# A change to a kernel

A Trainium2 kernel in raw Bass. Each change is traced through the code before it is run; then its result is given, and at the end why.

## The inputs

From the reference program:

~~~python
D_MODEL = 1024
BATCH = 1
SEQ = 512
DEPTH = 1
HEAD_DIM = 64
A_HEADS = 6
A_BRANCHES = ((128, 1), (512, 4), (2048, 16))
B_HEADS = 4
B_KEY_DIM = 32
B_VAL_DIM = 64
B_GATE_RANK = 16
B_GATE_TAU = 16.0
B_CHUNK = 16
C_HEADS = 6
C_BLOCK = 256
C_TOPK = 3
C_QCHUNK = 16
REL_BUCKETS = 32
REL_MAX_DIST = 2048
D_FF = 4 * D_MODEL
EPS = 1e-6
NEG_INF = -1e30
A_WIDTH = A_HEADS * HEAD_DIM
B_QK = B_HEADS * B_KEY_DIM
B_WIDTH = B_HEADS * B_VAL_DIM
C_WIDTH = C_HEADS * HEAD_DIM
MIX_WIDTH = A_WIDTH + B_WIDTH + C_WIDTH
IN_SIZES = (A_WIDTH, A_WIDTH, A_WIDTH, B_QK, B_QK, B_WIDTH, B_WIDTH, B_GATE_RANK, C_WIDTH, C_WIDTH, C_WIDTH)
IN_WIDTH = sum(IN_SIZES)
DEPTH_2 = 2
GRID_W = 64
CTX_LEN = 256
MLA_HEADS = 8
QK_NOPE = 64
QK_ROPE = 32
V_HEAD = 64
Q_LORA = 384
KV_LORA = 256
AXIS_ROPE = QK_ROPE // 2
ROPE_BASE = 10000.0
Q_BLOCK = 128
FNET_GROUPS = 4
FNET_GROUP_W = 64
FNET_W = FNET_GROUPS * FNET_GROUP_W
HYENA_W = 256
HYENA_CONV = 3
FILTER_EMB = 33
FILTER_ORDER = 64
OFF_Q = 0
def setup_inputs(seed=0):
    out = dict(first_inputs(seed))
    for name, value in second_inputs(seed + 1).items():
        if name != "x":
            out[name + "_2"] = value
    return out
def setup_inputs(seed=0):
    import zlib
    import numpy as np
    out = dict(_drawn_inputs(seed))
    spreads = {}
    factors = {'norm1_w': 3.53,
     'gla_b_a': 3.81,
     'gla_norm_w': 8.0,
     'norm2_w': 3.112,
     'final_norm_w': 2.7,
     'ctx_2': 4.752,
     'norm1_g_2': 3.416,
     'q_norm_g_2': 8.0,
     'kv_norm_g_2': 8.0,
     'hy_conv_b_2': 8.0,
     'hy_b1_2': 7.602,
     'hy_freq_2': 8.0,
     'hy_b2_2': 5.654,
     'norm2_g_2': 4.334}
    for name, (base, spread) in spreads.items():
        noise = np.random.default_rng([zlib.crc32(name.encode()), seed]).standard_normal(out[name].shape)
        drawn = base * np.exp(spread * noise) if base else spread * noise
        out[name] = __import__('jax').numpy.asarray(drawn.astype(out[name].dtype))
    for name, factor in factors.items():
        out[name] = (out[name] * factor).astype(out[name].dtype)
    return out
~~~

## The kernel

This version passes the check below. Parts that the changes do not touch are left out, as marked.

~~~python
import math
from contextlib import ExitStack
import numpy as np
import concourse.bass as bass
from concourse import mybir
F32 = mybir.dt.float32
F32R = mybir.dt.float32r
ALU = mybir.AluOpType
ACT = mybir.ActivationFunctionType
AX = mybir.AxisListType
P = 128
D = 1024
KT = D // P
S = 512
SC = 256
T2 = S + SC
# ... lines 17 to 19 left out
B_HEADS, B_DK, B_DV, B_RANK, B_CHUNK, B_TAU = 4, 32, 64, 16, 16, 16.0
# ... lines 21 to 25 left out
MH = 8
NOPE, ROPE = 64, 32
QL, KVL = 384, 256
HY = 256
SLOT = 1024
# ... lines 31 to 36 left out
STRIP = 640
# ... lines 38 to 43 left out
def shape_constants():
# ... lines 45 to 47 left out
    c["row"] = np.tile(np.arange(11) == 5, (P, 1)).astype(f64)
    two = (np.arange(P)[:, None] // 32 % 2) == (np.arange(P)[None, :] // 64)
# ... lines 50 to 52 left out
    c["not_first"] = np.tile((np.arange(S) % B_CHUNK != 0).astype(f64), (P, 1))
# ... lines 54 to 57 left out
    log_a = np.where((dist >= 0) & (times > 0), np.log(np.maximum(times, 1)), NEG)
    c["log_reach"] = np.zeros((P, STRIP))
    c["log_reach"][:A_HEADS] = log_a
    c["log_reach"][A_HEADS:A_HEADS + C_HEADS] = np.where(dist >= 0, 0.0, NEG)
    inv = (np.float32(10000.0) ** (-np.arange(0, 16, 2, dtype=np.float32) / 16)).astype(np.float32)
    tok = np.arange(S)
# ... lines 64 to 80 stand in the diff
def sequence_tables():
    out = {}
    for L, name in ((S, "x"), (SC, "c")):
        t = np.arange(L)
        by_parity = np.concatenate([t[0::2], t[1::2]])
# ... lines 86 to 101 left out
        ang = (np.float32(2.0 * math.pi) * t.astype(np.float32)[:, None] / np.float32(L) * fr).astype(np.float32)
        z = np.concatenate([pos, np.cos(ang), -np.sin(ang)], 1)
        lo, hi = math.log(1e-2) / 1.5, math.log(1e-2) / 0.3
# ... lines 105 to 113 left out
    flat, at = [], {}
    for k, rows in out.items():
        at[k] = (len(flat), len(rows), rows[0].shape[1])
# ... lines 117 to 122 left out
    plan, at = {}, 0
# ... lines 124 to 131 left out
class Ledger:
    def __init__(self, nc, stack, known):
        self.nc, self.stack, self.known = nc, stack, known
        self.sems, self.counts, self.at = {}, {}, {}
    def sem(self, name):
        if name not in self.sems:
            self.sems[name] = self.stack.enter_context(self.nc.semaphore(name))
        return self.sems[name]
    def did(self, name, key):
        assert (name, key) not in self.at, (name, key)
        self.counts[name] = self.counts.get(name, 0) + 1
        self.at[name, key] = self.counts[name]
        return self.sem(name), 1
    def when(self, name, key):
        return self.sem(name), (self.known[name, key] if self.known else 1)
class Dmas:
    def __init__(self, sem):
        self.sem, self.total = sem, 0
    def did(self):
        self.total += 16
        return self.sem, 16
def build(nc, dr, out_t, plan, known):
    with ExitStack() as top:
        led = Ledger(nc, top, known)
        did, when = led.did, led.when
        base = nc.sbuf_base + 31 & ~31
        free_at = [base]
        def keep(name, shape, dtype=F32):
            at = free_at[0]
            free_at[0] = at + (4 * int(np.prod(shape[1:])) + 31 & ~31)
            return nc.alloc_sbuf_tensor_at(name, shape, dtype, offset=at)
        ring = keep("weight_ring", [P, RING, SLOT])
        WS = keep("weight_split", [P, SPLIT_RING, 2, SLOT], F32R)
        squares_at = free_at[0]
# ... lines 166 to 172 stand in the diff
        gain_12 = keep("gain_of_both_norms", [P, KT])
        rs = keep("row_stats", [P, 1])
        small = {name: keep("s_" + name, [P, cols]) for name, cols in (
# ... lines 176 to 178 left out
        def place(name, shape, offset, dtype=F32):
            assert arena + offset + 4 * int(np.prod(shape[1:])) <= nc.sbuf_usable_end, name
            return nc.alloc_sbuf_tensor_at(name, shape, dtype, offset=arena + offset)
# ... lines 182 to 186 left out
        bucket_of = place("c_bucket_of", [P, STRIP], 70656)
        log_reach = place("c_log_reach", [P, STRIP], 73216)
# ... lines 189 to 210 left out
        LAT = place("latents", [P, 5, T2], 0)
        KR = place("k_rope", [P, T2], 15360)
# ... lines 213 to 220 left out
        IN = [place("spectrum_in_" + n, [P, S // P, 512], 43040 + 8192 * i) for i, n in enumerate(("cos", "sin"))]
        FE = place("fourier_even", [P, 512], 59424)
        FA = place("fourier_mid", [P, T2 // P, 512], 61472)
        VH = place("v_heads", [P, 2, MH * 2 * DH], 73760, F32R)
        OC = place("spectrum_odd", [P, 2, 512], 18464)
        PW = place("spectrum_tmp", [P, 512], 22560)
# ... lines 227 to 232 stand in the diff
        mla_st = place("mla_stat", [P, 3, 4], 70688)
        mla_lo = place("mla_low_part", [P, 2, 2 * P], 70752)
        HS_T2 = place("mix_split_2", [P, KT, 2, T2], 0, F32R)[:, :, :, :].rearrange("p k a c -> p a k c")
        G2 = place("hidden_2", [P, 2, 2 * GROUP, T2], 49152, F32R)
        act_tmp_2 = place("hidden_tmp_2", [P, 2, T2], 98304)
# ... lines 238 to 241 left out
        psum = top.enter_context(nc.psum_tensor("psum", [P, 8, 512], F32))
# ... lines 243 to 260 left out
            return x[:, 0:NCHUNK * w].rearrange("p (c w) -> p c w", w=w)
        bank_of = {}
# ... lines 263 to 269 stand in the diff
        late_sem = [led.sem(f"late_ring_{i}") for i in range(3)]
        late_cond_sem = led.sem("late_cond")
        mod_cond = led.sem("mod_cond")
        cond_in_sem, cond_saved_sem = led.sem("cond_in"), led.sem("cond_saved")
        rows_sem = led.sem("bias_rows_saved")
# ... lines 275 to 280 stand in the diff
        def lo_of(j):
            return "split_lo_pool" if j % 3 == 2 else "split_lo_vec"
        FINAL = 3 * P
        def sum_rows(nt, c):
            return FU[0:nt, 0, 0:P] if c == FINAL else SQ[0:nt, 1, c:c + P]
        LAST_APART = {"n1", "n2", "n3", "n3g", "l0n2", "l1n1", "l1n2", "fin"}
        def ring_of(i, a=0, z=SLOT, rows=P):
            return ring[0:rows, i % RING, a:z]
# ... lines 289 to 396 left out
        def streams_of(l):
            return [(0, S, "x")] if l else [(0, S, "x"), (S, T2, "c")]
        def tensor_program(pe):
# ... lines 400 to 414 left out
            def use_load(name, index, width=SLOT, split=False):
                i = len(loads)
                load_at[name, index] = i
                if split:
                    split_at[i] = len(split_use)
                    split_use[split_at[i]] = None
                loads.append((name, index, width, split))
                return i
# ... lines 423 to 844 left out
            def mid(l):
# ... lines 846 to 946 left out
                def back(lo, hi, nm):
                    L = hi - lo
# ... lines 949 to 983 left out
            def attention_2(l):
                tag, RG = f"mla{l}", ranges_of(l)
# ... lines 986 to 1005 stand in the diff
                    for r, (lo, hi) in enumerate(XB):
                        b = take(1, "turn")
# ... lines 1008 to 1016 left out
                def logits(n):
                    u, i = items[n]
                    h, q0, nq, k0, w = units[u]
# ... lines 1020 to 1026 left out
                    nb = 1 if w <= 512 else 2
                    b = take(2, "logits")
                    bank_of[tag, "logits", n] = b
# ... lines 1030 to 1042 stand in the diff
                        freed[b + r] = [(tag + "_act", ("exp", n))]
                def turned(n):
                    u, i = items[n]
# ... lines 1046 to 1055 left out
                def values(hv):
                    u, n0 = halves[hv]
                    h, _, _, k0, w = units[u]
# ... lines 1059 to 1069 left out
                def out_pair():
                    out, tiles = f"out2_{l}", [(m, ("w_out2", (l, m))) for m in range(2)]
                    bs = [take(2, "logits") for _ in tiles]
# ... lines 1073 to 1075 left out
                    yield from product_as_made(out, tiles, HS_T2, RG, lambda i: ((f"mix2_{l}_act", ("hi", i)), mix2_lo(l, i)),
                                               lambda m, r: (out + "_vec", ("add", m, r)), bs, at, MIX2)
# ... lines 1078 to 1099 left out
            def block_2(l):
                RG = ranges_of(l)
# ... lines 1102 to 1121 left out
        def vector_program(ve):
# ... lines 1123 to 1141 left out
                ve.tensor_tensor(buf[:, 0, a:z], buf[:, 0, a:z], tmp[:, a:z], ALU.add).then_inc(*did(tag + "_vec", ("sum", n)))
# ... lines 1143 to 1165 left out
                            ve.tensor_tensor(lo, tmp, hi.bitcast(F32), ALU.subtract).then_inc(*did(tag + "_vec", ("lo", t, r)))
# ... lines 1167 to 1174 left out
                        ve.scalar_tensor_tensor(out=x[:, a:z], in0=x[:, a:z], scalar=gain(t), in1=bank(bank_of[tag, "spread"] + r, z - a),
                                                op0=ALU.mult, op1=ALU.mult).then_inc(*did(tag + "_vec", ("scaled", t, r)))
# ... lines 1177 to 1254 left out
                    ve.tensor_tensor_scan(Bc[:, :], C["not_first"][:, :], la[:, :], 0.0, ALU.mult, ALU.add).then_inc(*did("gla_vec", "b"))
# ... lines 1256 to 1336 left out
                ve.scalar_tensor_tensor(out=att_p[i][:, :], in0=bank(bank_of["att", "logits", n], w), scalar=DH ** -0.5,
                                        in1=ST[:, u % 2, 384 - i * P:384 - i * P + w], op0=ALU.mult, op1=ALU.add).then_inc(*did("att_vec", ("bias", n)))
# ... lines 1339 to 1350 left out
                ve.tensor_copy(prob_columns(u, i), bank(bank_of["att", "turn", n], (i + 1) * P).rearrange("p (t q) -> p t q", q=P)).then_inc(*did("att_vec", ("probT", n)))
# ... lines 1352 to 1357 left out
                ve.tensor_copy(mix_1((5 if g else 0) + h // 2)[r0:r0 + DH], two(psum[r0:r0 + DH, bank_of["att", "values", u], :])).then_inc(*did("att_vec", ("mix", u)))
# ... lines 1359 to 1370 left out
                def keep(i):
                    if IN1.index(i) % 2:
                        ve.wait_ge(*when("gemm", ("in1", i)))
                        for name, key in in1_home_free(i):
                            ve.wait_ge(*when(name, key))
                        ve.tensor_copy(*in1_kept(i, bank_of["in1", i])).then_inc(*did("in1_vec", ("keep", i)))
# ... lines 1377 to 1445 left out
                                ve.tensor_tensor(x, ps, x, ALU.add).then_inc(*did(tag + "_vec", ("add", m, r)))
# ... lines 1447 to 1450 left out
            def mlp(tag, w1, w2, HS, G, act_tmp, ranges, gate, work, sums, gained=None):
                hi = ranges[-1][1]
                for g in range(NGROUP + 1):
# ... lines 1454 to 1465 left out
                    if g > 0:
                        for m in range(0, KT, 2):
                            stage(*w2(g - 1, m // 2))
                            for i in range(2):
                                for r, (a, z) in enumerate(ranges):
# ... lines 1471 to 1474 left out
                                    x, ps = X[:, m + i, a:z], psum[:, bank_of[tag, "down", g - 1, m + i] + r, 0:z - a]
                                    if gate is None:
                                        ve.tensor_tensor(x, ps, x, ALU.add).then_inc(*did(tag + "_vec", ("down", g - 1, m + i, r)))
# ... lines 1478 to 1494 left out
            def between_blocks():
                ve.wait_ge(*when("n3_pe", "sums"))
                ps = psum[:, bank_of["n3", "sums"], :]
# ... lines 1498 to 1520 left out
                        ve.tensor_scalar(d, ps, vec(bias_name, 0, 64), vec(f"ffr_{l}", 0, 64), ALU.add, ALU.mult).then_inc(*did(tag + "_vec", ("sine", which)))
                        magic = 1.5 * 2 ** 23
                        ve.wait_ge(*when(tag + "_vec", ("sine", which)))
                        ve.tensor_scalar(n_, d, 1.0 / (2 * math.pi), magic, ALU.mult, ALU.add).then_inc(*did(tag + "_vec", ("turns", which)))
                        ve.wait_ge(*when(tag + "_vec", ("turns", which)))
                        ve.tensor_scalar(n_, n_, magic, None, ALU.subtract).then_inc(*did(tag + "_vec", ("whole", which)))
# ... lines 1527 to 1533 left out
                            ve.scalar_tensor_tensor(out=d, in0=n_, scalar=-c, in1=d, op0=ALU.mult, op1=ALU.add).then_inc(*did(tag + "_vec", ("less", which, i)))
                        ve.wait_ge(*when(tag + "_vec", ("less", which, 2)))
                        ve.tensor_scalar(d, d, 3.1415925, -3.1415925, ALU.min, ALU.max).then_inc(*did(tag + "_vec", ("angle", which)))
# ... lines 1537 to 1565 left out
                                ve.tensor_tensor(fh1[:, :], fh1[:, :], fraw[:, j, :], ALU.add).then_inc(*did(tag + "_vec", ("abs", t)))
# ... lines 1567 to 1570 left out
            def in_projection_2(l):
                RG, streams = ranges_of(l), streams_of(l)
# ... lines 1573 to 1578 left out
                def conv(i, j):
                    for r, (a, z) in enumerate(RG):
                        ps = psum[:, bank_of[tag, i] + r, 0:z - a]
# ... lines 1582 to 1587 left out
                def make_z(i):
                    ve.wait_ge(*when(tag + "_vec", ("after", 4 + i, len(RG) - 1)))
                    ve.tensor_tensor(U[:, 2 + i, 0:hi_all], U[:, 2 + i, 0:hi_all], U[:, 4 + i, 0:hi_all], ALU.mult).then_inc(*did(tag + "_vec", ("z", i)))
                def rope_key(i):
                    a, z = XB[0]
                    ps = psum[:, bank_of[tag, i], 0:z - a]
# ... lines 1594 to 1603 stand in the diff
                        conv(i, j)
                        return
                    if kind == "rope":
                        rope_key(i)
                        return
                    dst = LAT if kind == "latent" else FU
                    for r, (a, z) in enumerate(in2_span(l, i)):
                        if (i + r) % 2:
                            ve.wait_ge(*when("gemm", (tag, i)))
                            ve.tensor_copy(dst[:, j, a:z], psum[:, bank_of[tag, i] + r, 0:z - a]).then_inc(*did(tag + "_vec", ("keep", i, r)))
# ... lines 1614 to 1646 left out
            def mid(l):
                tag, in2 = f"mid{l}", f"in2_{l}"
                streams = streams_of(l)
                def halves(t):
                    up = FA[:, t + (2 if t < 4 else 1), :]
                    ps = bank(bank_of[tag, "mid", t])
                    ve.wait_ge(*when(tag + "_act", ("mid", t + (2 if t < 4 else 1))))
                    ve.wait_ge(*when(tag + "_pe", ("mid", t)))
                    ve.tensor_tensor(FA[:, t, :], ps, up, ALU.add).then_inc(*did(tag + "_vec", ("plus", t)))
                    ve.wait_ge(*when(tag + "_vec", ("plus", t)))
                    ve.tensor_tensor(up, ps, up, ALU.subtract).then_inc(*did(tag + "_vec", ("less", t)))
# ... lines 1658 to 1681 left out
                        ve.tensor_copy(IN[1][:, t, 0:HY], IN[0][:, t, 0:HY]).then_inc(*did(tag + "_vec", ("z_in", nm, t)))
                def combine(nm, f, cs):
                    ps, odd, x = bank(bank_of[tag, "spectrum", nm, f][cs]), OC[:, cs, :], spectrum(nm, f, cs)
# ... lines 1685 to 1691 left out
                    ve.tensor_tensor(x[:, 0, :], ps, odd, ALU.add).then_inc(*did(tag + "_vec", ("plus_odd", nm, f, cs)))
                    a, b = (ps, odd) if cs == 0 else (odd, ps)
                    ve.tensor_tensor(x[:, 1, :], a, b, ALU.subtract).then_inc(*did(tag + "_vec", ("less_odd", nm, f, cs)))
# ... lines 1695 to 1703 left out
                        ve.tensor_tensor(rr, re[:, :, 0:HY], re[:, :, HY:512], ALU.mult).then_inc(*did(tag + "_vec", ("y_rr", nm, f)))
                        combine(nm, f, 1)
                        ve.wait_ge(*when(tag + "_vec", ("less_odd", nm, f, 1)))
                        ve.tensor_tensor(ii, im[:, :, 0:HY], im[:, :, HY:512], ALU.mult).then_inc(*did(tag + "_vec", ("y_ii", nm, f)))
                        ve.tensor_tensor(ri, re[:, :, 0:HY], im[:, :, HY:512], ALU.mult).then_inc(*did(tag + "_vec", ("y_ri", nm, f)))
                        ve.wait_ge(*when(tag + "_vec", ("y_ii", nm, f)))
                        ve.tensor_tensor(rr, rr, ii, ALU.subtract).then_inc(*did(tag + "_vec", ("y_real", nm, f)))
                        ve.tensor_tensor(ir, im[:, :, 0:HY], re[:, :, HY:512], ALU.mult).then_inc(*did(tag + "_vec", ("y_ir", nm, f)))
# ... lines 1712 to 1718 left out
                        ve.tensor_tensor(Y[:, 2 * f, 0, :], rr[:, 0, :], rr[:, 1, :], ALU.add).then_inc(*did(tag + "_vec", ("y_plus", nm, f)))
                        ve.tensor_tensor(Y[:, 2 * f + 1, 0, :], rr[:, 0, :], rr[:, 1, :], ALU.subtract).then_inc(*did(tag + "_vec", ("y_re", nm, f)))
                        ve.wait_ge(*when(tag + "_vec", ("y_ir", nm, f)))
                        ve.tensor_tensor(ri, ri, ir, ALU.add).then_inc(*did(tag + "_vec", ("y_imag", nm, f)))
                        ve.wait_ge(*when(tag + "_vec", ("y_imag", nm, f)))
                        ve.tensor_tensor(Y[:, 2 * f, 1, :], ri[:, 0, :], ri[:, 1, :], ALU.subtract).then_inc(*did(tag + "_vec", ("y_less", nm, f)))
                        ve.tensor_tensor(Y[:, 2 * f + 1, 1, :], ri[:, 0, :], ri[:, 1, :], ALU.add).then_inc(*did(tag + "_vec", ("y_im", nm, f)))
                def back(si, lo, hi, nm):
                    L = hi - lo
# ... lines 1728 to 1733 left out
                    for ct in range(2):
# ... lines 1735 to 1741 left out
                        ve.tensor_tensor(H2[:, 6 + ct, lo:hi], U[:, ct, lo:hi], z, ALU.mult).then_inc(*did(tag + "_vec", ("hyena", nm, ct)))
# ... lines 1743 to 1757 left out
            def attention_2(l):
                tag, RG = f"mla{l}", ranges_of(l)
                units, items, halves = mla_units(l), mla_items(l), mla_halves(l)
# ... lines 1761 to 1783 stand in the diff
                        if h > 2:
                            ve.wait_ge(*when(tag + "_pe", ("logits", last_logits[h - 3])))
                        ve.tensor_copy(KH[0:64, h % 3, lo:hi], psum[0:64, bank_of[tag, "k", p, r], 0:hi - lo]).then_inc(*did(tag + "_vec", ("k", p, r)))
                        yield
                def feed(n):
                    u, i = items[n]
                    h, k0 = units[u][0], units[u][3]
# ... lines 1791 to 1799 left out
                def exps(n):
                    w, nb = units[items[n][0]][4], 1 if units[items[n][0]][4] <= 512 else 2
                    ve.wait_ge(*when(tag + "_pe", ("logits", n)))
                    if n > 2:
                        ve.wait_ge(*when(tag + "_act", ("prob", n - 3)))
                    ve.tensor_reduce(mla_st[:, n % 3, 0:1], bank(bank_of[tag, "logits", n], w, nb), AX.X, ALU.max, negate=True).then_inc(*did(tag + "_vec", ("max", n)))
# ... lines 1806 to 1839 left out
            def block_2(l):
                RG = ranges_of(l)
# ... lines 1842 to 1863 left out
        def scalar_program(ac):
# ... lines 1865 to 1885 left out
            def root(tag, nt, n, factor=1):
                ac.wait_ge(*when(tag + "_pe", "sums"))
                ac.activation(sum_rows(nt, 0), psum[0:nt, bank_of[tag, "sums"], 0:P], ACT.Sqrt, bias=vec("eps", 0 if factor == 1 else 1, nt),
                              scale=factor / n).then_inc(*did(tag + "_act", ("root", 0)))
# ... lines 1890 to 1978 left out
            def mixers():
# ... lines 1980 to 2003 left out
                def keep(i):
                    if IN1.index(i) % 2 == 0:
                        ac.wait_ge(*when("gemm", ("in1", i)))
                        for name, key in in1_home_free(i):
                            ac.wait_ge(*when(name, key))
                        ac.copy(*in1_kept(i, bank_of["in1", i])).then_inc(*did("in1_act", ("keep", i)))
# ... lines 2010 to 2062 left out
                split_mix_1(KT - 1)
            def split_mix(l, i):
                att, t, hi = f"mla{l}", MIX2[i], ranges_of(l)[-1][1]
# ... lines 2066 to 2072 stand in the diff
                if i == 6:
                    ac.wait_ge(*when(att + "_pe", ("turned", n, mla_turns(l, n)[-1][0])))
                if t < 4:
                    hv = max(v for v, (u, _) in enumerate(mla_halves(l)) if mla_units(l)[u][0] <= 2 * t + 1)
                    ac.wait_ge(*when(att + "_vec", ("mix", hv)))
                ac.copy(mix2_part(0, i, hi), H2[:, t, 0:hi]).then_inc(*did(f"mix2_{l}_act", ("hi", i)))
# ... lines 2079 to 2143 left out
            def filters(l):
                yield
                for si, (lo, hi, nm) in enumerate(streams_of(l)):
# ... lines 2147 to 2152 left out
                    for t0 in range(0, nt, 2):
                        for t in (t0, t0 + 1):
# ... lines 2155 to 2158 left out
                            else:
                                ac.wait_ge(*when(tag + "_pool", ("minus", t)))
# ... lines 2161 to 2163 left out
            def in_projection_2(l):
                RG = ranges_of(l)
# ... lines 2166 to 2170 left out
                def evac(i):
                    _, kind, j = IN2[i]
                    for r, (a, z) in enumerate(in2_span(l, i)):
                        ps = psum[:, bank_of[tag, i] + r, 0:z - a]
                        if kind == "conv":
                            ac.wait_ge(*when("gemm", (tag, i)))
                            ac.activation(U[:, j, a:z], ps, ACT.Identity, bias=vecs[:, cb + j:cb + j + 1],
                                          scale=vecs[:, cw + 6 + j:cw + 7 + j]).then_inc(*did(tag + "_act", ("conv", j, r)))
# ... lines 2179 to 2185 stand in the diff
                            ac.copy(dst[:, j, a:z], ps).then_inc(*did(tag + "_act", ("keep", i, r)))
                for i in range(2):
# ... lines 2188 to 2192 left out
                for i in range(2, 14):
# ... lines 2194 to 2196 left out
                    if i == 7:
                        ac.wait_ge(*when(tag + "_vec", "rope_key"))
# ... lines 2199 to 2204 left out
                    if i == 10:
                        ac.wait_ge(*when(f"qn{l}_vec", ("scaled", 2, len(RG) - 1)))
# ... lines 2207 to 2214 left out
            def mid(l):
# ... lines 2216 to 2235 left out
                def put_in(lo, hi, nm):
                    if nm == "c":
                        ac.wait_ge(*when("table", bank_of[tag, "spectrum_load", "x", 1]))
                    for t in range((hi - lo) // P):
                        ac.wait_ge(*when(tag + "_pe", ("z", nm, t)))
                        ac.copy(IN[0][:, t, 0:HY], psum[:, bank_of[tag, "z", nm, t], 0:HY]).then_inc(*did(tag + "_act", ("z_in", nm, t)))
                def multiply_spectra(lo, hi, nm):
                    for f in range(half_tiles(nm)):
                        for cs in range(2):
# ... lines 2245 to 2248 left out
                            ac.copy(OC[:, cs, :], bank(b)).then_inc(*did(tag + "_act", ("odd", nm, f, cs)))
# ... lines 2250 to 2261 left out
            def attention_2(l):
                tag, RG = f"mla{l}", ranges_of(l)
                units, items, halves = mla_units(l), mla_items(l), mla_halves(l)
                last_logits = {}
                for n, (u, i) in enumerate(items):
# ... lines 2267 to 2284 stand in the diff
                        ac.wait_ge(*when(tag + "_vec", ("k", p, r)))
                        if h > 2:
                            ac.wait_ge(*when(tag + "_pe", ("logits", last_logits[h - 3])))
                        ac.copy(KH[0:64, h % 3, lo:hi], psum[64:128, bank_of[tag, "k", p, r], 0:hi - lo]).then_inc(*did(tag + "_act", ("k", p, r)))
                        yield
                def feed(n):
                    u, i = items[n]
                    h, k0 = units[u][0], units[u][3]
# ... lines 2293 to 2343 left out
            def block_2(l):
                RG = ranges_of(l)
# ... lines 2346 to 2362 left out
        def gpsimd_program(po):
# ... lines 2364 to 2518 left out
            def mid(l):
                tag, in2 = f"mid{l}", f"in2_{l}"
                streams = streams_of(l)
                def put_in(lo, hi, nm):
# ... lines 2523 to 2527 left out
                    for t in (nt - 2, nt - 1):
                        po.wait_ge(*filter_saved(l, nm, t))
# ... lines 2530 to 2535 stand in the diff
                po.tensor_tensor(FA[:, 0, :], FA[:, 0, :], FA[:, 1, :], ALU.subtract).then_inc(*did(tag + "_pool", ("even", 1)))
                if l == 0:
                    put_in(*streams[1])
            def attention_2(l):
                tag, RG = f"mla{l}", ranges_of(l)
                units, items = mla_units(l), mla_items(l)
                last_logits = {}
# ... lines 2543 to 2553 stand in the diff
                for m in range(KT):
                    stage("w_out1", m)
                normed_split("n2", HS_T1, X1, None)
                mlp("mlp1", lambda f: ("w_ff1", f), lambda g, m: ("w_ff2", (g, m)), act_tmp_1, X1)
            def block_2(l):
# ... lines 2559 to 2564 stand in the diff
                split_mix(l)
                for m in range(KT):
                    stage("w_out2", (l, m))
                normed_split(tag, HS_T2, RG, 1)
                mlp(f"mlp2_{l}", lambda f: ("w_mlp1", (l, f)), lambda g, m: ("w_mlp2", (l, g, m)), act_tmp_2, RG)
# ... lines 2570 to 2572 left out
        def sync_program(sy):
            at = [0]
            def fill(upto):
                while at[0] <= upto and at[0] < len(loads):
# ... lines 2577 to 2579 left out
                    if i >= RING:
# ... lines 2581 to 2583 left out
                        else:
                            sy.wait_ge(*when(*done_with.get(i - RING, ("table", i - RING))))
                    src = dr[name][index % 1000] if name == "tables" else dr[name][index[0]] if name == "w_uv" else dr[name][index]
                    sy.dma_start(ring_of(i, 0, w), src if w == SLOT else src[:, 0:w]).then_inc(ring_sem[i % RING], 16)
# ... lines 2588 to 2651 left out
def tiles(w, cols):
    return slots_of(w[:, cols])
def lay_out(a):
# ... lines 2655 to 2660 left out
    AQ, AK, AV, BQ, BK, BV, BR, BA, CQ, CK, CV, _ = np.cumsum([0, 384, 384, 384, 128, 128, 256, 256, 16, 384, 384, 384])
# ... lines 2662 to 2673 left out
    swap = np.where(j % 16 < 8, j + 8, j - 8)
    w2 = a["w_in_2"]
    off_kr, off_f = QL + KVL, QL + KVL + ROPE
    st = [P * i for i in range(5)] + [off_f + P * i for i in range(8)]
    pad = np.zeros((D, 64), np.float32)
# ... lines 2679 to 2687 stand in the diff
    d["w_uk"] = np.stack([np.stack([tiles(ukv[l], nope(p)) for p in range(4)]) for l in range(2)])
    d["w_uv"] = np.stack([tiles(ukv[l], vals) for l in range(2)])
    d["w_out2"] = np.stack([np.stack([tiles(a["w_out_2"][l], c) for c in cols(KT)]) for l in range(2)])
    d["w_mlp1"] = np.stack([np.stack([tiles(a["w_mlp1_2"][l], c) for c in cols(FT)]) for l in range(2)])
    d["w_mlp2"] = np.stack([ff2(a["w_mlp2_2"][l]) for l in range(2)])
# ... lines 2693 to 2718 left out
def kernel(**inputs):
# ... lines 2720 to 2722 left out
    def blank():
        nc = bacc.Bacc("TRN2", target_bir_lowering=False, num_devices=1)
        dr = {n: nc.dram_tensor("in_" + n, a.shape, F32, kind="ExternalInput").ap() for n, a in arrays.items()}
        return nc, dr, nc.dram_tensor("out_t", (P, KT, S), F32, kind="ExternalOutput").ap()
    counted = build(*blank(), at, None)
    nc, dr, out_t = blank()
# ... lines 2729 to 2732 left out
~~~

## The check

Each version is built for the chip and then run in the instruction-level simulator with its race detector on. The run must end, and the outputs must be finite and agree with the reference within bounds. A version can fail by a data race, a semaphore race, a deadlock, NaN or inf, wrong values, a read of memory that it has not written, or a refusal by the build. The simulator fills memory that was never written with NaN and refuses most reads of bytes that still belong to an earlier tile.

## Change 1, to the kernel above

~~~diff
--- before.py
+++ after.py
@@ -64,17 +64,18 @@
     ang = np.concatenate([(tok // 64).astype(np.float32)[:, None] * inv, (tok % 64).astype(np.float32)[:, None] * inv], 1)
     j = np.arange(ROPE)
     which = j // 16 * 8 + j % 8
-    c["rope"] = np.zeros((P, S))
-    c["rope"][64:96] = np.cos(ang)[:, which].T
-    c["rope"][96:128] = (np.sin(ang)[:, which] * np.where(j % 16 < 8, -1.0, 1.0)).T
+    c["rope"] = np.tile(np.cos(ang)[:, which].T, (P // ROPE, 1))
+    c["rope_sin"] = np.tile(np.sin(ang)[:, which].T, (P // ROPE, 1))
+    first_half = np.where(np.arange(P) % 16 < 8, 1.0, -1.0)
+    c["sign"] = np.stack([-first_half, first_half], 1)
     g = np.arange(P)
     same = g[:, None] // 64 == g[None, :] // 64
     a = 2 * np.pi * ((g[:, None] % 64) * (g[None, :] % 64) % 64) / 64
     c["dft64"] = np.concatenate([np.cos(a) * same, np.sin(a) * same], 1)
     return {k: v.astype(np.float32) for k, v in c.items()}
-CONSTS = ["ident", "row", "spread", "mean64", "in_chunk", "not_first", "bucket_of", "log_reach", "rope", "dft64"]
+CONSTS = ["ident", "row", "spread", "mean64", "in_chunk", "not_first", "bucket_of", "log_reach", "rope", "rope_sin", "sign", "dft64"]
 CONST_W = {"ident": P, "row": 11, "spread": P, "mean64": P, "in_chunk": P // B_CHUNK, "not_first": S,
-           "bucket_of": STRIP, "log_reach": STRIP, "rope": S, "dft64": 2 * P}
+           "bucket_of": STRIP, "log_reach": STRIP, "rope": S, "rope_sin": S, "sign": 2, "dft64": 2 * P}
 def slots_of(table):
     k, m = table.shape
     return np.ascontiguousarray(table.reshape(k // P, P, m).transpose(1, 0, 2).reshape(P, -1))
@@ -166,7 +167,7 @@
         SQ = keep("squares", [P, 2, T2])
         SQF = keep("shifted", [P, T2])
         X = keep("residual", [P, KT, T2])
-        C = {n: keep("c_" + n, [P, CONST_W[n]]) for n in CONSTS if n not in ("bucket_of", "log_reach")}
+        C = {n: keep("c_" + n, [P, CONST_W[n]]) for n in CONSTS if n not in ("bucket_of", "log_reach", "rope_sin")}
         vecs = keep("vecs", [P, VECS])
         MOD = keep("modulation", [P, 2, 2, 48])
         GS = keep("gain_scale", [P, 2, 2, 2, KT])
@@ -227,6 +228,9 @@
         SP = place("spectrum", [P, 6, 512], 86240)
         Y = place("spectrum_product", [P, S // P, 2, HY], 61472)
         QH = place("q_heads", [P, 3, T2], 18464)
+        q_sin = place("rope_sin", [P, S], 81952)
+        k_sin = SQF[:, 0:S]
+        q_turn = SQ[:, 0, :]
         KH = place("k_heads", [P, 3, T2], 27680)
         mla_p = place("mla_prob", [P, 3, T2], 36896)
         mla_pt = place("mla_probT", [P, 2, 2, T2 // P, 2 * P], 46112, F32R)
@@ -263,7 +267,7 @@
         loads, load_at, split_at, split_use, done_with, next_split = [], {}, {}, {}, {}, {}
         inputs_first, inputs_rest, inputs_strips = (Dmas(led.sem("inputs_" + n)) for n in ("first", "rest", "strips"))
         inputs_context = Dmas(led.sem("inputs_context"))
-        FIRST, REST, THREE = 3 * 16, (5 + 6) * 16, 2 * 16
+        FIRST, REST, THREE = 3 * 16, (5 + 7) * 16, 2 * 16
         x_sem = [led.sem(f"x_{i}") for i in range(4)]
         ring_sem = [led.sem(f"ring_{i}") for i in range(RING)]
         mod_sem = [led.sem(f"mod_ring_{i}") for i in range(4)]
@@ -275,6 +279,7 @@
         strip_sem = [led.sem("strip_load_0"), led.sem("strip_load_1")]
         filter_sem = [led.sem("filter_saved_0"), led.sem("filter_saved_1")]
         filter_load_sem = led.sem("filter_load")
+        k_sin_sem, q_sin_sem = led.sem("k_sin_loaded"), led.sem("q_sin_loaded")
         stored_sem = led.sem("stored")
         def landed(i):
             return ring_sem[i % RING], 16 * (i // RING + 1)
@@ -986,20 +991,20 @@
                 units, items, halves = mla_units(l), mla_items(l), mla_halves(l)
                 pe.wait_ge(*when(f"mid{l}_vec", ("v", 5)))
                 def make_pair(p):
-                    i = use_load("w_uq", (l, p), 2 * 3 * P)
+                    i = use_load("w_uq", (l, p), (1 if p % 2 else 2) * 3 * P)
                     pe.wait_ge(*landed(i))
-                    for h in (2 * p, 2 * p + 1):
+                    for what in ("q",) if p % 2 else ("rope", "q"):
                         for r, (lo, hi) in enumerate(RG):
                             b = take(1, "turn")
-                            bank_of[tag, "q", h, r] = b
+                            bank_of[tag, what, p, r] = b
                             wait_bank(b)
+                            at = 3 if what == "rope" else 0
                             for k in range(3):
-                                m = pe.matmul(psum[:, b, 0:hi - lo], ring_of(i, ((h % 2) * 3 + k) * P, ((h % 2) * 3 + k + 1) * P),
-                                              LAT[:, k, lo:hi], start=k == 0, stop=k == 2)
-                            m.then_inc(*did(tag + "_pe", ("q", h, r)))
-                            freed[b] = [(tag + "_act", ("q", h, r))]
-                            if (h, r) == (2 * p + 1, len(RG) - 1):
-                                done_with[i] = (tag + "_pe", ("q", h, r))
+                                m = pe.matmul(psum[:, b, 0:hi - lo], ring_of(i, (at + k) * P, (at + k + 1) * P), LAT[:, k, lo:hi], start=k == 0, stop=k == 2)
+                            m.then_inc(*did(tag + "_pe", (what, p, r)))
+                            freed[b] = [(tag + "_vec", ("rope", p, r)) if what == "rope" else (tag + "_act", ("q", 2 * p + 1, r))]
+                            if what == "q" and r == len(RG) - 1:
+                                done_with[i] = (tag + "_pe", ("q", p, r))
                             yield
                     i = use_load("w_uk", (l, p), 2 * P)
                     pe.wait_ge(*landed(i))
@@ -1030,13 +1035,17 @@
                     wait_bank(*range(b, b + nb))
                     if i == 0:
                         pe.wait_ge(*when(tag + "_act", ("q", h, len(RG) - 1)))
+                        pe.wait_ge(*when(tag + "_vec", ("q_rope", h)))
                         pe.wait_ge(*when(tag + "_act", ("k", h // 2, 1)))
                         pe.wait_ge(*when(tag + "_vec", ("k", h // 2, 1)))
-                        pe.wait_ge(*when(tag + "_pool", ("k_rope", h)))
+                        if h < 3:
+                            pe.wait_ge(*when(tag + "_pool", ("k_rope", h)))
+                        if k0 == S:
+                            pe.wait_ge(*when(tag + "_pool", ("q_context", h)))
                     q = q0 + P * i
                     for off in range(0, w, 512):
                         pw = min(512, w - off)
-                        m = pe.matmul(psum[:, b + off // 512, 0:pw], QH[0:96, h % 3, q:q + P], KH[0:96, h % 3, k0 + off:k0 + off + pw],
+                        m = pe.matmul(psum[:, b + off // 512, 0:pw], QH[:, h % 3, q:q + P], KH[:, h % 3, k0 + off:k0 + off + pw],
                                       start=True, stop=True)
                     m.then_inc(*did(tag + "_pe", ("logits", n)))
                     for r in range(nb):
@@ -1594,10 +1603,16 @@
                     ve.wait_ge(*when("gemm", (tag, i)))
                     ve.wait_ge(inputs_rest.sem, REST)
                     ve.wait_ge(*when(("n3" if l == 0 else "l1n1") + "_pool", ("lo", 7, 1)))
-                    ve.tensor_tensor(SQ[64:96, 0, 0:S], ps[64:96], C["rope"][64:96, :], ALU.mult).then_inc(*did(tag + "_vec", "rope_cos"))
-                    ve.tensor_tensor(SQ[64:96, 1, 0:S], ps[96:128], C["rope"][96:128, :], ALU.mult).then_inc(*did(tag + "_vec", "rope"))
+                    cos, minus, plus = C["rope"], C["sign"][96:128, 0:1], C["sign"][96:128, 1:2]
+                    ve.tensor_tensor(SQ[64:96, 0, 0:S], ps[64:96], cos[64:96, :], ALU.mult).then_inc(*did(tag + "_vec", "rope_cos"))
+                    ve.scalar_tensor_tensor(out=SQ[96:128, 1, 0:S], in0=ps[96:128], scalar=plus, in1=cos[96:128, :], op0=ALU.mult,
+                                            op1=ALU.mult).then_inc(*did(tag + "_vec", "rope_swapped_cos"))
+                    ve.wait_ge(k_sin_sem, 16 * (l + 1))
+                    ve.tensor_tensor(SQ[96:128, 0, 0:S], ps[64:96], k_sin[64:96, :], ALU.mult).then_inc(*did(tag + "_vec", "rope_sin"))
+                    ve.scalar_tensor_tensor(out=SQ[64:96, 1, 0:S], in0=ps[96:128], scalar=minus, in1=k_sin[96:128, :], op0=ALU.mult,
+                                            op1=ALU.mult).then_inc(*did(tag + "_vec", "rope"))
                     ve.wait_ge(*when(tag + "_vec", "rope"))
-                    ve.tensor_tensor(KR[64:96, a:z], SQ[64:96, 0, 0:S], SQ[64:96, 1, 0:S], ALU.add).then_inc(*did(tag + "_vec", "rope_key"))
+                    ve.tensor_tensor(KR[64:128, a:z], SQ[64:128, 0, 0:S], SQ[64:128, 1, 0:S], ALU.add).then_inc(*did(tag + "_vec", "rope_key"))
                 def evac(i):
                     _, kind, j = IN2[i]
                     if kind == "conv":
@@ -1761,23 +1776,33 @@
                 last_logits = {}
                 for n, (u, i) in enumerate(items):
                     last_logits[units[u][0]] = n
+                def turn_query(h):
+                    p, m = h // 4 * 2, 32 * (h % 4)
+                    x = q_turn[m:m + 32, 0:S]
+                    ve.wait_ge(*when(tag + "_vec", ("rope", p, 0)))
+                    if h > 2:
+                        ve.wait_ge(*when(tag + "_pe", ("logits", last_logits[h - 3])))
+                    ve.tensor_tensor(QH[64:96, h % 3, 0:S], x, C["rope"][m:m + 32, :], ALU.mult).then_inc(*did(tag + "_vec", ("q_cos", h)))
+                    if h == 0:
+                        ve.wait_ge(q_sin_sem, 16 * (l + 1))
+                    ve.tensor_tensor(QH[96:128, h % 3, 0:S], x, q_sin[m:m + 32, :], ALU.mult).then_inc(*did(tag + "_vec", ("q_rope", h)))
                 def make_pair(p):
-                    for h in (2 * p, 2 * p + 1):
+                    if p % 2 == 0:
                         for r, (lo, hi) in enumerate(RG):
-                            if r == 0:
-                                b = bank_of[tag, "q", h, 0]
-                                ve.wait_ge(*when(tag + "_pe", ("q", h, 0)))
-                                if h == 0:
-                                    ve.wait_ge(*when(f"mid{l}_vec", ("hyena", streams_of(l)[-1][2], 1)))
-                                else:
-                                    ve.wait_ge(*when(tag + "_vec", ("q_rope", h - 1)))
-                                if h > 2:
-                                    ve.wait_ge(*when(tag + "_pe", ("logits", last_logits[h - 3])))
-                                ve.tensor_tensor(SQ[64:96, 0, 0:S], psum[64:96, b, 0:S], C["rope"][64:96, :], ALU.mult).then_inc(*did(tag + "_vec", ("q_cos", h)))
-                                ve.tensor_tensor(SQ[64:96, 1, 0:S], psum[96:128, b, 0:S], C["rope"][96:128, :], ALU.mult).then_inc(*did(tag + "_vec", ("q_sin", h)))
-                                ve.wait_ge(*when(tag + "_vec", ("q_sin", h)))
-                                ve.tensor_tensor(QH[64:96, h % 3, 0:S], SQ[64:96, 0, 0:S], SQ[64:96, 1, 0:S], ALU.add).then_inc(*did(tag + "_vec", ("q_rope", h)))
+                            ve.wait_ge(*when(tag + "_pe", ("rope", p, r)))
+                            if p == 0 and r == 0:
+                                ve.wait_ge(*when(f"mid{l}_vec", ("hyena", streams_of(l)[-1][2], 1)))
+                            if p and r == 0:
+                                ve.wait_ge(*when(tag + "_vec", ("q_rope", 2 * p - 1)))
+                            if p and r == 1:
+                                ve.wait_ge(*when(tag + "_pool", ("q_context", 2 * p - 1)))
+                            ve.tensor_copy(q_turn[:, lo:hi], psum[:, bank_of[tag, "rope", p, r], 0:hi - lo]).then_inc(*did(tag + "_vec", ("rope", p, r)))
                             yield
+                    turn_query(2 * p)
+                    yield
+                    turn_query(2 * p + 1)
+                    if l == 0:
+                        yield
                     for r, (lo, hi) in enumerate(XB):
                         h = 2 * p
                         ve.wait_ge(*when(tag + "_pe", ("k", p, r)))
@@ -2066,7 +2091,7 @@
                 n = len(mla_items(l)) - 1
                 if i == 0:
                     ac.wait_ge(*when(att + "_pe", ("k", MH // 2 - 1, 1)))
-                    ac.wait_ge(*when(att + "_pool", ("k_rope", MH - 1)))
+                    ac.wait_ge(*when(att + "_pool", ("k_rope", 2)))
                     ac.wait_ge(*when(f"mid{l}_act", ("fourier", streams_of(l)[-1][2], 0)))
                 if i == 3:
                     ac.wait_ge(*when(att + "_pe", ("logits", n)))
@@ -2179,7 +2204,8 @@
                         elif kind == "rope":
                             if r == 1:
                                 ac.wait_ge(*when("gemm", (tag, i)))
-                                ac.copy(KR[64:96, a:z], ps[64:96]).then_inc(*did(tag + "_act", ("keep", i, r)))
+                                ac.copy(KR[64:96, a:z], ps[64:96]).then_inc(*did(tag + "_act", ("plain", i)))
+                                ac.activation(KR[96:128, a:z], ps[96:128], ACT.Identity, scale=C["sign"][96:128, 1:2]).then_inc(*did(tag + "_act", ("keep", i, r)))
                         elif (i + r) % 2 == 0:
                             dst = LAT if kind == "latent" else FU
                             ac.wait_ge(*when("gemm", (tag, i)))
@@ -2267,18 +2293,17 @@
                     last_logits[units[u][0]] = n
                 ac.wait_ge(*when(f"mid{l}_vec", ("hyena", streams_of(l)[-1][2], 1)))
                 def make_pair(p):
-                    for h in (2 * p, 2 * p + 1):
-                        for r, (lo, hi) in enumerate(RG):
-                            b = bank_of[tag, "q", h, r]
-                            ac.wait_ge(*when(tag + "_pe", ("q", h, r)))
+                    if p % 2 == 0:
+                        for _ in RG:
+                            yield
+                    for r, (lo, hi) in enumerate(RG):
+                        ac.wait_ge(*when(tag + "_pe", ("q", p, r)))
+                        for h in (2 * p, 2 * p + 1):
                             if h > 2:
                                 ac.wait_ge(*when(tag + "_pe", ("logits", last_logits[h - 3])))
-                            if r == 0:
-                                ac.wait_ge(*when(tag + "_vec", ("q_sin", h)))
-                                ac.copy(QH[0:64, h % 3, 0:S], psum[0:64, b, 0:S]).then_inc(*did(tag + "_act", ("q", h, r)))
-                            else:
-                                ac.copy(QH[0:96, h % 3, lo:hi], psum[0:96, b, 0:hi - lo]).then_inc(*did(tag + "_act", ("q", h, r)))
-                            yield
+                            half = psum[64 * (h % 2):64 * (h % 2) + 64, bank_of[tag, "q", p, r], 0:hi - lo]
+                            ac.copy(QH[0:64, h % 3, lo:hi], half).then_inc(*did(tag + "_act", ("q", h, r)))
+                        yield
                     for r, (lo, hi) in enumerate(XB):
                         h = 2 * p + 1
                         ac.wait_ge(*when(tag + "_pe", ("k", p, r)))
@@ -2530,6 +2555,7 @@
                     for c in range(2):
                         po.dma_start(IN[c][:, 0:nt, HY:512], FILTERS[l][nm][:, :, c, :]).then_inc(filter_load_sem, 16)
                 put_in(*streams[0])
+                po.dma_start(q_sin[:, :], dr["c_rope_sin"]).then_inc(q_sin_sem, 16)
                 po.wait_ge(*when(tag + "_vec", ("plus", 1)))
                 po.tensor_tensor(FE[:, :], FA[:, 0, :], FA[:, 1, :], ALU.add).then_inc(*did(tag + "_pool", ("even", 0)))
                 po.wait_ge(*when(tag + "_pool", ("even", 0)))
@@ -2543,11 +2569,21 @@
                 for n, (u, i) in enumerate(items):
                     last_logits[units[u][0]] = n
                 po.wait_ge(*when(f"mid{l}_vec", ("hyena", streams_of(l)[-1][2], 1)))
-                for h in range(MH):
-                    if h > 2:
-                        po.wait_ge(*when(tag + "_pe", ("logits", last_logits[h - 3])))
-                    po.tensor_copy(KH[64:96, h % 3, :], KR[64:96, :]).then_inc(*did(tag + "_pool", ("k_rope", h)))
-                po.wait_ge(*when(tag + "_pool", ("k_rope", MH - 1)))
+                for h in range(3):
+                    if h:
+                        po.wait_ge(*when(tag + "_pool", ("k_rope", h - 1)))
+                    po.tensor_copy(KH[64:128, h, :], KR[64:128, :]).then_inc(*did(tag + "_pool", ("k_rope", h)))
+                po.wait_ge(*when(tag + "_pool", ("k_rope", 2)))
+                if l == 0:
+                    po.memset(QH[96:128, :, S:T2], 0.0).then_inc(*did(tag + "_pool", "no_turn"))
+                    for h in range(MH):
+                        m = 32 * (h % 4)
+                        po.wait_ge(*when(tag + "_pool", ("q_context", h - 1) if h else "no_turn"))
+                        po.wait_ge(*when(tag + "_vec", ("rope", h // 4 * 2, 1)))
+                        if h > 2:
+                            po.wait_ge(*when(tag + "_pe", ("logits", last_logits[h - 3])))
+                        po.tensor_copy(QH[64:96, h % 3, S:T2], q_turn[m:m + 32, S:T2]).then_inc(*did(tag + "_pool", ("q_context", h)))
+                po.wait_ge(*when(tag + "_pool", ("q_context", MH - 1) if l == 0 else ("k_rope", 2)))
                 split_lo(load_at["w_out2", (l, 0)] + 1)
             def block_1():
                 mixers()
@@ -2559,6 +2595,8 @@
                 RG = ranges_of(l)
                 tag = f"l{l}n2"
                 normed_split("n3" if l == 0 else "l1n1", HS_2, XB, 1)
+                po.wait_ge(*when(("n3" if l == 0 else "l1n1") + "_pool", ("lo", KT - 1, 1)))
+                po.dma_start(k_sin[64:128, :], dr["c_rope_sin"][64:128, :]).then_inc(k_sin_sem, 16)
                 in_projection_2(l)
                 mid(l)
                 attention_2(l)
@@ -2679,9 +2717,9 @@
     kr = [slots_of(np.concatenate([pad, w2[l][:, off_kr + j], w2[l][:, off_kr + swap]], 1)) for l in range(2)]
     d["w_in2"] = np.stack([np.stack([tiles(w2[l], slice(s, s + P)) for s in st] + [kr[l]]) for l in range(2)])
     uq = a["w_uq_2"]
-    head = lambda h: np.concatenate([96 * h + np.arange(64), 96 * h + 64 + j, 96 * h + 64 + swap])
-    d["w_uq"] = np.stack([np.stack([np.concatenate([tiles(uq[l], head(2 * p)), tiles(uq[l], head(2 * p + 1))], 1)
-                                    for p in range(4)]) for l in range(2)])
+    two_heads = lambda p: np.concatenate([96 * h + np.arange(64) for h in (2 * p, 2 * p + 1)])
+    turns = lambda p: np.concatenate([96 * h + 64 + j for h in range(p // 2 * 4, p // 2 * 4 + 4)])
+    d["w_uq"] = np.stack([np.stack([np.concatenate([tiles(uq[l], two_heads(p)), tiles(uq[l], turns(p))], 1) for p in range(4)]) for l in range(2)])
     ukv = a["w_ukv_2"]
     nope = lambda p: np.concatenate([128 * (2 * p + i) + np.arange(64) for i in range(2)])
     vals = np.concatenate([128 * h + 64 + np.arange(64) for h in range(MH)])
~~~

### Trace

1. The hunks in order.
- Constants: `rope` becomes cos tiled over 128 rows; new `rope_sin` [P,S] and `sign` [P,2].
- `C` gains `sign`; `rope_sin` is not kept.
- New homes: `q_sin` at arena 81952, `k_sin = SQF[:, 0:S]`, `q_turn = SQ[:, 0, :]`.
- `REST` goes from 11·16 to 12·16. New semaphores `k_sin_sem`, `q_sin_sem`.
- PE `make_pair`: a "rope" bank for even p, one "q" bank per pair and range.
- PE `logits`: new waits, contraction over 128 rows.
- DVE `rope_key`: four products, `KR[64:128]`.
- DVE `turn_query` and `make_pair`.
- ACT `split_mix` waits `k_rope` 2. ACT context key gains rows 96:128. ACT q copies take PSUM halves.
- Pool: `q_sin` DMA in `mid`, three `KH` copies, memset, `q_context` copies, `k_sin` DMA in `block_2`.
- Host: `w_uq` = `two_heads` then `turns`.

2. Algebra. With σ = −1 for j%16<8, R(k)_j = k_j cos + σ_j k_swap sin. `minus` = −first_half = σ, so `KR[64:96]` = k cos + σ k_swap sin = R(k). The logit Σ R(q)_j R(k)_j equals Σ q_j cos R(k)_j + Σ q_j sin·(−σ_j) R(k)_swap(j), because `which` is equal for j and swap(j). Here −σ_j R(k)_swap = plus·k_swap cos + k_j sin, which is `SQ[96:128,1]` + `SQ[96:128,0]`. For context keys R(k)=k, and rows 96:128 need plus·k_swap, which the ACT activation writes. Context queries get raw q in rows 64:96 and zero in 96:128. The mathematics agrees.

3. Weights. `two_heads` gives 128 columns, 3 k-tiles, slot columns 0:384 (at=0); `turns` fills 384:768 (at=3). Widths 768 and 384 fit SLOT 1024. Row m = 32·(h%4) of the rope bank of p = h//4·2 is head h. Indices match.

4. `REST`. `C` gains exactly one name, `sign`, so one more DMA: 12·16 = 192. The issuing loop is left out.

5. Operands. In `rope_key` each instruction has one PSUM tensor input. The scalar and SBUF input of both `scalar_tensor_tensor` start at 96. The final add has both inputs at 64. In `turn_query`, x and the table both start at m. The ACT scale pointer and input start at 96. Pool touches SBUF only. No illegal operand appears.

6. Space and overlap of `q_sin`. It spans 81952 to 84000; `VH` spans 73760 + 2·1024·4 = 81952 if DH is 64, and `SP` starts at 86240. `IN[1]` ends at 59424, `FA` at 73760. `G2` (from 49152, below 98304) covers these bytes, but the previous MLP precedes `mid` through the norm and in-projection. The in-projection buffers (lines 213 to 220) are left out. The DMA follows the waits of `put_in`, `filter_saved` among them. Reader: `ve.wait_ge(q_sin_sem, 16 * (l + 1))` at h=0, 16 then 32. No overlap shows in the printed lines.

7. `k_sin` in `SQF`. Pool waits `("lo", KT-1, 1)` of its own norm split before the DMA, and the DVE waits `k_sin_sem` before `rope_sin`. Rows read, 64:128, are the rows loaded. Other users of `SQF` during the in-projection are left out.

8. `q_turn` reuse. p=0,r=0 waits `hyena`. p=2,r=0 waits `q_rope` 3; p=2,r=1 waits pool `q_context` 3, which needs `rope` (0,1) and the last logits of head 0. `turn_query` waits `("rope", p, 0)` before reading. The pool waits `("rope", h//4*2, 1)`. Both directions are closed.

9. `KH[64:128]`. Written once per layer for slots 0 to 2; k copies touch rows 0:64 only, so the rows persist. PE waits `k_rope` for h<3. For l=1, `KR[96:128, S:T2]` comes from the ACT `r == 1` branch like rows 64:96. `QH[96:128, :, S:T2]` is zeroed before `q_context` 0, and PE waits `q_context` when `k0 == S`, which fits `streams_of(0)` only.

10. Yield counts. l=0, RG has 2 ranges: PE even p yields 4, odd 2. DVE even: 2+1+1 = 4; odd: 1+1 = 2. ACT even 2+2, odd 2. l=1, one range: PE 2 and 1; DVE even 1+1 = 2, odd 1; ACT 2 and 1. The three generators stay in step.

11. Position of each head inside a pair. In the passing code head 2p and head 2p+1 were separate steps, and head h waits `last_logits[h - 3]` because of slot h%3. So the later head had its wait at a later step: for l=0 steps 2 and 3 of 4, for l=1 step 1. Now ACT handles both heads in the first q step: `for h in (2 * p, 2 * p + 1): if h > 2: ac.wait_ge(... last_logits[h - 3])`. For p=1 the very first step waits for the last logits of head 0. For p=2, h=5 waits for the last logits of head 2, and for p=3, h=7 waits for head 4. In l=1 the DVE does `turn_query(2p+1)` after the single yield, so it runs with the first k step.

12. Can that wait close a cycle? PE `logits(n)` calls `wait_bank` on banks freed by ACT `("exp", n)`. If ACT stands at h=3 while head 0 still has items whose banks need an earlier `exp` queued behind this step, PE never issues `last_logits[0]`. With `take(2, "logits")` the logits pool holds few items, so PE can be only a few items ahead of ACT's `exp`. The outcome depends on where `feed` places each step among the items. `feed` (lines 1791 to 1799, 2293 onward, and the PE driver) is left out.

13. What the printed lines bound. With three slots, head 3 cannot be written before head 0 ends, so in the old code pair 1's second head was already due no earlier than during head 1. Head 2 must be ready when head 1 ends. If pair p is fed during head 2p−1 (`feed` reads h and k0 of the item), then head 2p−2 = (2p+1)−3 has finished in l=1, and moving the wait earlier within that feed is harmless. In l=0, heads have x and context units; `last_logits` takes the last of them, and the same holds when units run head by head. The k copy for h=2p+1 carries the same wait in the passing code. The cycle is not shown by printed lines.

14. Bank release. The q bank is read only by ACT now, freed at `("q", 2p+1, r)`, the later copy; the rope bank only by DVE. The removed `q_sin` wait made ACT's `("q", h, r)` cover the DVE's reads of the same bank, and the DVE no longer reads the q bank. DVE and ACT write different partitions of `QH`. PE waits `q` (h, last r) and `q_rope`, which counts after `q_cos`.

15. Forecast. No fault is established by the printed lines. Possible ones, in order: a deadlock from step 12 if `feed` starts a pair too early, then a race on `SQF` or the `q_sin` bytes with unprinted users. The riskiest new access is the `k_sin` DMA into `SQF`, closed by `po.wait_ge(... ("lo", KT - 1, 1))` before it and `ve.wait_ge(k_sin_sem, 16 * (l + 1))` after. The version is expected to pass, with moderate confidence.

Verdict before the run: it passes the check (chance of passing: 57 in 100).

### Result

The version passed the check. It also gave the right result on a Trainium2 chip.

## Why change 1 passed

A near version failed with a data race:

~~~text
RaceCondition: Serialization hazard (Pool instruction with Q7 core 2 writing SBUF partitions 96-111 then Pool instruction with Q7 core 0 writing SBUF partitions 96-111): the earlier instruction is Pool instruction #178 and engine Pool is only synchronized with Pool instructions through #175 when the current instruction issues; two Q7 cores both reading, or both writing, the same 16 SBUF partitions at the same time can corrupt data and hang the Pool engine (seen on trn2 hardware). Make the Pool engine wait for the earlier instruction's completion before it issues the current one.
Earlier instruction:
[cut]
~~~

From that version to this one:

~~~diff
--- before.py
+++ after.py
@@ -2571,11 +2571,13 @@
                 po.wait_ge(*when(f"mid{l}_vec", ("hyena", streams_of(l)[-1][2], 1)))
                 for h in range(3):
+                    if h:
+                        po.wait_ge(*when(tag + "_pool", ("k_rope", h - 1)))
                     po.tensor_copy(KH[64:128, h, :], KR[64:128, :]).then_inc(*did(tag + "_pool", ("k_rope", h)))
-                    if l == 0:
-                        po.memset(QH[96:128, h, S:T2], 0.0).then_inc(*did(tag + "_pool", ("no_turn", h)))
+                po.wait_ge(*when(tag + "_pool", ("k_rope", 2)))
                 if l == 0:
-                    po.wait_ge(*when(tag + "_pool", ("no_turn", 2)))
+                    po.memset(QH[96:128, :, S:T2], 0.0).then_inc(*did(tag + "_pool", "no_turn"))
                     for h in range(MH):
                         m = 32 * (h % 4)
+                        po.wait_ge(*when(tag + "_pool", ("q_context", h - 1) if h else "no_turn"))
                         po.wait_ge(*when(tag + "_vec", ("rope", h // 4 * 2, 1)))
                         if h > 2:
~~~

The weakest place was the new run of Pool instructions in `attention_2`. The near version put `po.memset(QH[96:128, h, S:T2], 0.0)` directly behind `po.tensor_copy(KH[64:128, h, :], KR[64:128, :])` with no wait. The tensors differ, but both instructions write partitions 96-111.

The deciding rule comes from the message: two Q7 cores may not both write, or both read, the same 16 partitions at once. Core 2 then core 0 fits counting cores from each instruction's start partition: (96−64)/16 = 2 for the copy, (96−96)/16 = 0 for the memset. So #178 is likely a `KH` copy and the later instruction a memset.

The Trainium skill, "GPSIMD Engine Reference", agrees that consecutive Pool instructions are no barrier between cores, but states it for a read after a write.

This version issues one memset, behind `po.wait_ge(*when(tag + "_pool", ("k_rope", 2)))`, and chains each `q_context` copy to the previous one or to `no_turn`. The kernel before the change had no memset there, and its copies all covered `64:96`. Whether the waits between the three `KH` copies are needed alone is not run, and the near version on a chip is not run.

The trace in hindsight. No step reached the deciding risk. Step 9 ordered the `KH` copies and the memset by data dependence but never tested Pool neighbours sharing partitions 96-111, and step 15 named the `k_sin` DMA as riskiest. Steps 2, 3, 8 and 14 closed real risks correctly.

Step 5 is false in "each instruction has one PSUM tensor input": four of the five in `rope_key` do; the final add reads two SBUF inputs.

Steps 4, 6, 7, 9, 10, 12 and 13 rested partly on left-out lines (`DH`, `in2_span`, `ranges_of`, `feed`). The result settles them for this check: no deadlock from the earlier `last_logits[h - 3]` wait, and no race reported on `SQF` or `q_sin`.

To carry over. When a change puts Pool instructions next to each other that start at different partitions but share a 16-partition block, check for a completion wait between them, even when they touch different tensors.
